# A change to a kernel

A Trainium2 kernel in Tile. Each change is traced through the code before it is run; then its result is given, and at the end why.

## The inputs

From the reference program:

~~~python
D_MODEL = 2048
BATCH = 1
SEQ = 512
DEPTH = 1
D_M = D_MODEL
N_M_HEADS = 8
M_V_DIM = D_M // N_M_HEADS
M_QK_DIM = M_V_DIM // 2
D_QK = N_M_HEADS * M_QK_DIM
D_G = D_MODEL
N_G_HEADS = 8
G_DIM = D_G // N_G_HEADS
D_MIX = D_M + D_G
CHUNK = 128
CONV_W = 4
EPS = 1e-6
COL_SIZES = (D_QK, D_QK, D_M, D_M, D_M, N_M_HEADS, N_M_HEADS, D_G, D_G, D_G)
D_IN = sum(COL_SIZES)
_first_inputs = first_inputs
_narrow_inputs = first_inputs
DEPTH_2 = 2
N_META = 16
D_MIX_2 = D_MODEL
CONV_W_2 = D_MIX_2 // 4
CONV_K = 31
HEAD_DIM = 64
N_HEADS = (D_MIX_2 // 2) // HEAD_DIM
N_KV = 4
GROUP = N_HEADS // N_KV
ATT_W = N_HEADS * HEAD_DIM
KV_W = N_KV * HEAD_DIM
WINDOW = 128
BLOCK = 128
ROT_DIM = HEAD_DIM // 4
ROPE_THETA = 500000.0
LRU_W = D_MIX_2 // 4
LRU_HEADS = 8
LRU_HEAD_DIM = LRU_W // LRU_HEADS
LRU_CONV_K = 4
LRU_C = 8.0
IN_WIDTHS = (CONV_W_2, CONV_W_2, CONV_W_2,
             ATT_W, KV_W, KV_W, ATT_W,
             LRU_W, LRU_W)
IN_TOTAL = sum(IN_WIDTHS)
LN_EPS = 1e-5
def setup_inputs(seed=0):
    out = dict(first_inputs(seed))
    for name, value in second_inputs(seed + 1).items():
        if name != "x":
            out[name + "_2"] = value
    return out
def setup_inputs(seed=0):
    import zlib
    import numpy as np
    out = dict(_drawn_inputs(seed))
    spreads = {}
    factors = {'ln_in_g_2': 2.855,
     'conv_dw_b_2': 8.0,
     'conv_ln_g_2': 52.567,
     'conv_ln_b_2': 53.044,
     'conv_pw_b_2': 38.531,
     'attn_sinks_2': 47.819,
     'lru_conv_b_2': 7.919,
     'lru_ba_2': 196.26,
     'lru_bx_2': 64.0,
     'ln_in_b_2': 3.76}
    for name, (base, spread) in spreads.items():
        noise = np.random.default_rng([zlib.crc32(name.encode()), seed]).standard_normal(out[name].shape)
        drawn = base * np.exp(spread * noise) if base else spread * noise
        out[name] = __import__('jax').numpy.asarray(drawn.astype(out[name].dtype))
    for name, factor in factors.items():
        out[name] = (out[name] * factor).astype(out[name].dtype)
    return out
~~~

## The kernel

This version passes the check below. Parts that the changes do not touch are left out, as marked.

~~~python
import numpy as np
from contextlib import ExitStack
import concourse.bass as bass
import concourse.tile as tile
from concourse import mybir
from concourse._compat import with_exitstack
from concourse.masks import make_identity
F32 = mybir.dt.float32
F32R = mybir.dt.float32r
I32 = mybir.dt.int32
BF16 = mybir.dt.bfloat16
AF = mybir.ActivationFunctionType
ALU = mybir.AluOpType
AX = mybir.AxisListType
PSUM = bass.MemoryType.PSUM
DRAM = bass.MemoryType.DRAM
P = 128
D = 2048
KT = D // P
S = 512
NCH = S // P
NH = 8
NEG = -1e30
META = 16
L2 = S + META
SLOT = L2 + 2
HALF = L2 // 2
PO = 512 - HALF
NSLOT = 64
ADD, SUB, MUL, MAXOP, MINOP = ALU.add, ALU.subtract, ALU.mult, ALU.max, ALU.min
class Ctx:
    pass
def copy_hi_lo(nc, hi, lo, src):
    a = nc.scalar.copy(hi, src)
    b = nc.vector.tensor_tensor(lo, src, hi.bitcast(F32), op=SUB)
    return a, b
def rsqrt_newton(nc, y, x, tmp, seed):
    nc.vector.tensor_scalar(seed, x.bitcast(I32), -0.5, 1597463007.0, MUL, ADD)
    cur = seed.bitcast(F32)
    for _ in range(3):
        nc.vector.scalar_tensor_tensor(tmp, cur, -0.5, cur, MUL, MUL)
        nc.vector.tensor_tensor(tmp, tmp, x, op=MUL)
        nc.vector.scalar_tensor_tensor(y, tmp, 1.5, cur, ADD, MUL)
        cur = y
def log1p_of_unit(nc, out, e, pool, shape, tag):
    d = pool.tile(shape, F32, tag=tag, name="l1d")
    t = pool.tile(shape, F32, tag=tag, name="l1t")
    nc.vector.tensor_scalar(d, e, 2.0, None, ADD)
    nc.vector.reciprocal(d, d)
    nc.vector.tensor_tensor(t, e, d, op=MUL)
    nc.vector.tensor_tensor(d, t, t, op=MUL)
    nc.vector.tensor_scalar(out, d, 2.0 / 15.0, 2.0 / 13.0, MUL, ADD)
    for n in (11, 9, 7, 5, 3, 1):
        nc.vector.tensor_tensor(out, out, d, op=MUL)
        nc.vector.tensor_scalar(out, out, 2.0 / n, None, ADD)
    nc.vector.tensor_tensor(out, out, t, op=MUL)
class Net:
    def __init__(self, ctx, tc, a):
        self.ctx, self.tc, self.nc, self.a = ctx, tc, tc.nc, a
        nc = self.nc
        self.share, self.turn = False, 0
        self.params, self.raw = {}, [None] * KT
        pool = lambda name, bufs, **k: ctx.enter_context(tc.tile_pool(name=name, bufs=bufs, **k))
        self.const = pool("const", 1)
        self.big = pool("big", NSLOT)
        self.wraw = pool("wraw", 3)
        self.whi = pool("whi", 2)
        self.wlo = pool("wlo", 2)
        self.tiny = pool("tiny", 2)
        self.pacc = pool("pacc", 2, space=PSUM)
        self.psm = pool("psm", 4, space=PSUM)
        self.dram = pool("dram", 1, space=DRAM)
        self.ident = self.const.tile([P, P], F32, name="ident")
        make_identity(nc, self.ident)
        self.ones = self.const.tile([P, P], F32, name="ones")
        nc.vector.memset(self.ones, 1.0)
    def slot(self, n=L2, dt=F32, name="slot"):
        return self.big.tile([P, n], dt, tag="big", name=name)
    def acc(self):
        return self.pacc.tile([P, 1024], F32, tag="acc", name="acc")
    def bank(self, name="sm"):
        return self.psm.tile([P, 512], F32, tag="sm", name=name)
    def after(self, ins, other):
        self.tc.add_manual_dep(ins.ins, other.ins.name, mybir.DependencyInfo(mybir.DependencyClass.NoSync, mybir.DependencyReason.DATA),
                               reason="slots in order")
    def weights(self, view):
        nc = self.nc
        views = view if isinstance(view, list) else [view]
        shape = [P] + [len(views)] * (len(views) > 1) + list(views[0].shape[1:])
        raw = self.wraw.tile(shape, F32, tag="raw", name="raw")
        for i, v in enumerate(views):
            nc.sync.dma_start(raw[:, i] if len(views) > 1 else raw, v)
        hi = self.whi.tile(shape, F32R, tag="hi", name="whi")
        lo = self.wlo.tile(shape, F32R, tag="lo", name="wlo")
        nc.scalar.copy(hi, raw)
        self.turn = (self.turn + 1) % 2
        eng = nc.gpsimd if self.share and self.turn else nc.vector
        eng.tensor_tensor(lo, raw, hi.bitcast(F32), op=SUB)
        return hi, lo
    def mm3(self, outs, wh, wl, xh, xl, first, last):
        mm = self.nc.tensor.matmul
        for o, s in outs:
            mm(o, wh, xh[:, s], start=first, stop=False)
        for o, s in outs:
            mm(o, wh, xl[:, s], start=False, stop=False)
        for o, s in outs:
            mm(o, wl, xh[:, s], start=False, stop=last)
    def stack(self, name, parts, pool=None, rows=None):
        nc = self.nc
        n = sum(int(np.prod(p.shape)) // P for p in parts)
        if rows is None:
            rows = self.const.tile([P, P], F32, tag="stackrows", name=name + "_rows")
        at = 0
        for p in parts:
            k = int(np.prod(p.shape)) // P
            src = p
            if len(p.shape) == 2:
                src = p.rearrange("a b -> (a b)")
            nc.gpsimd.dma_start(rows[at:at + k, :], src.rearrange("(k p) -> k p", p=P))
            at += k
        ps = self.bank()
        nc.tensor.transpose(ps[:, :n], rows[:n, :], self.ident[:n, :n])
        out = (pool or self.const).tile([P, n], F32, name=name)
        nc.vector.tensor_copy(out, ps[:, :n])
        return out
    def bcast_rows(self, cols, n, ps):
        for c in range(n):
            self.nc.tensor.matmul(ps[:, c * P:(c + 1) * P], cols[:, c:c + 1].to_broadcast([P, P]), self.ident,
                                  start=True, stop=True)
        return ps[:, :n * P]
    def block1(self):
        nc, a, tc = self.nc, self.a, self.tc
        with ExitStack() as ctx:
            pool = lambda name, bufs, **k: ctx.enter_context(tc.tile_pool(name=name, bufs=bufs, **k))
# ... lines 135 to 138 left out
            self.xT = self.dram.tile([KT, P, S], F32, name="xT")
# ... lines 140 to 147 left out
            self.cb = self.const.tile([P, KT], F32, name="cb")
            nc.vector.tensor_scalar(self.cb, cb, 0.5, None, MUL)
            self.mw4 = self.const.tile([P, KT], F32, name="mw4")
# ... lines 151 to 156 left out
    def load_x(self):
        nc, a = self.nc, self.a
        x = a["x"].rearrange("o t d -> (o t) d")
        ss = self.cst1.tile([P, NCH, 4], F32, name="ss")
# ... lines 161 to 168 left out
        for j in range(4):
            xt = [xts[j, c] for c in range(NCH)]
            for c, t in enumerate(xt):
                junk = self.w2k.tile([P, S], F32, tag="w2k", name="junk")
# ... lines 173 to 188 left out
        self.ss = ss
    def norm_x(self):
        nc = self.nc
        ms = self.cst1.tile([P, NCH], F32, name="ms")
        nc.vector.tensor_reduce(ms, self.ss, AX.X, ADD)
        nc.vector.tensor_scalar(ms, ms, 1.0 / D, 1e-6, MUL, ADD)
        r, tmp, seed = (self.cst1.tile([P, NCH], dt, name=n) for n, dt in (("r", F32), ("rt", F32), ("ri", I32)))
# ... lines 196 to 198 left out
        for k in range(KT):
            xs = self.w2k.tile([P, S], F32, tag="w2k", name="xs")
# ... lines 201 to 204 left out
    def proj1(self, col):
        w = self.a["w_in"][:, col:col + 256].rearrange("(k p) c -> p k c", p=P)
        ps = self.acc()
        for kc in range(KT // 4):
            wh, wl = self.ahead.pop(0) if self.ahead else self.weights(w[:, kc * 4:kc * 4 + 4, :])
            for k4 in range(4):
                k = kc * 4 + k4
                for j in range(2):
                    self.mm3([(ps[:, j * S:(j + 1) * S], slice(0, S))], wh[:, k4, j * P:(j + 1) * P],
                             wl[:, k4, j * P:(j + 1) * P], self.Xh[k], self.Xl[k], k == 0, k == KT - 1)
        return ps
    def proj1_tok(self, col):
        mm = self.nc.tensor.matmul
        w = self.a["w_in"][:, col:col + 256].rearrange("(k p) c -> p k c", p=P)
        ps = self.acc()
# ... lines 220 to 231 left out
    def gates1(self):
        nc, a, c1 = self.nc, self.a, self.cst1
        G = 40
        raw = self.wraw.tile([P, KT, G], F32, tag="raw", name="graw")
        nc.gpsimd.memset(raw, 0.0)
        w = a["w_in"].rearrange("(k p) c -> p k c", p=P)
        for at, col in ((0, 8192), (32, 8200)):
            nc.gpsimd.dma_start(raw[:, :, at:at + NH], w[:, :, col:col + NH])
        wh = self.whi.tile([P, KT, G], F32R, tag="hi", name="ghi")
        wl = self.wlo.tile([P, KT, G], F32R, tag="lo", name="glo")
        copy_hi_lo(nc, wh, wl, raw)
        ps = self.bank("gps")
        for k in range(KT):
            self.mm3([(ps[:G, :], slice(0, S))], wh[:, k, :], wl[:, k, :], self.Xh[k], self.Xl[k], k == 0, k == KT - 1)
        bi = c1.tile([NH, 1], F32, name="bi")
        bf = c1.tile([NH, 1], F32, name="bf")
        nc.gpsimd.dma_start(bi, a["b_igate"].rearrange("(h o) -> h o", o=1))
        nc.gpsimd.dma_start(bf, a["b_fgate"].rearrange("(h o) -> h o", o=1))
        tmp = lambda n: self.w2k.tile([NH, S], F32, tag="w2k", name=n)
# ... lines 251 to 256 left out
        nc.scalar.activation(e, e, AF.Exp, scale=-1.0)
# ... lines 258 to 260 left out
        one = self.ones[:NH, 0:1]
# ... lines 262 to 264 left out
        self.Mrow = c1.tile([NH, S], F32, name="Mrow")
        m = c1.tile([NH, NCH + 1], F32, name="m")
        nc.vector.memset(m, 0.0)
        sf = c1.tile([NH, NCH], F32, name="sf")
        for c in range(NCH):
            s = slice(c * P, (c + 1) * P)
            L = slice((c + 1) * P - 1, (c + 1) * P)
# ... lines 272 to 281 left out
        ps = self.bank("g4ps")
# ... lines 283 to 285 left out
        self.ga = c1.tile([P, NCH, NH], F32, name="ga")
        nc.vector.tensor_copy(self.ga, pv[:, :, 0:NH])
        self.gx = c1.tile([P, 3, NCH, NH], F32, name="gx")
        for i in range(3):
            nc.scalar.activation(self.gx[:, i], pv[:, :, 32 * (i + 1):32 * (i + 1) + NH], AF.Exp)
        dg = c1.tile([NH, NH, NCH], F32, name="dg")
        nc.vector.tensor_tensor(dg, sf[:, None, :].to_broadcast([NH, NH, NCH]),
                                self.ident[:NH, :NH, None].to_broadcast([NH, NH, NCH]), op=MUL)
        ps = self.bank("sfps")
        nc.tensor.matmul(ps[:, :NH * NCH], self.ones[:NH, :], dg.rearrange("p h c -> p (h c)"), start=True, stop=True)
        self.sfb = c1.tile([P, NH, NCH], F32, name="sfb")
        nc.vector.tensor_copy(self.sfb.rearrange("p h c -> p (h c)"), ps[:, :NH * NCH])
        self.negI = c1.tile([NH, NH], F32, name="negI")
        nc.vector.tensor_scalar(self.negI, self.ident[:NH, :NH], -1.0, None, MUL)
        self.cmask = c1.tile([P, P], F32, name="cmask")
# ... lines 301 to 303 left out
    def conv_silu(self, ps, ch, scale, rb=None):
        nc = self.nc
        if rb is not None:
            t = self.w2k.tile([P, S], F32, tag="w2k", name="psr")
# ... lines 308 to 310 left out
        acc = self.w2k.tile([P, S], F32, tag="w2k", name="cacc")
# ... lines 312 to 321 left out
    def mlstm_all(self):
        nc = self.nc
        for pair in range(NH // 2):
# ... lines 325 to 332 left out
            for j in range(2):
                h = pair * 2 + j
                vps = self.proj1_tok(2048 + h * 256)
                va = self.w4k.tile([P, NCH, 257], F32, tag="w4k", name="va")
# ... lines 337 to 345 left out
                for i in range(2):
                    z = zps[:, i * S:(i + 1) * S]
                    th = self.w2k.tile([P, S], F32, tag="w2k", name="thz")
# ... lines 349 to 353 left out
    def mlstm_head(self, h, q, k, va, y):
        nc = self.nc
        mm = nc.tensor.matmul
        w2k = lambda n: self.w2k.tile([P, S], F32, tag="w2k", name=n)
# ... lines 358 to 363 left out
        E = w2k("E")
# ... lines 365 to 372 left out
        kw = self.sm1.tile([P, NCH - 1, P], F32, tag="kw", name="kw", bufs=1)
        for c in range(NCH - 1):
            nc.scalar.activation(kw[:, c], kps[:, C4[c]], AF.Copy, scale=self.gx[:, 2, c, h:h + 1])
        num = self.w4k.tile([P, NCH, 257], F32, tag="w4k", name="num")
        C = None
        for c in range(NCH):
# ... lines 379 to 382 left out
            else:
                ips = self.bank("ips")
                mm(ips[:, :257], q[:, C4[c]], C, start=True, stop=True)
                t2 = self.sm1.tile([P, 257], F32, tag="t2", name="t2")
                nc.scalar.activation(t2, ips[:, :257], AF.Copy, scale=self.gx[:, 0, c, h:h + 1])
                nc.vector.tensor_tensor(num[:, c], nps[:, :257], t2, op=ADD)
            if c < NCH - 1:
                dps = self.bank("dps")
                mm(dps[:, :257], kw[:, c], va[:, c], start=True, stop=True)
                Cn = self.sm1.tile([P, 257], F32, tag="C", name="C")
# ... lines 393 to 396 left out
                C = Cn
        t4 = lambda n, dt=F32: self.tiny.tile([P, NCH], dt, tag=n, name=n)
# ... lines 399 to 403 left out
        for c in range(NCH):
            junk = self.sm1.tile([P, 256], BF16, tag="junk", name="junk", bufs=1)
# ... lines 406 to 417 left out
    def sgu_all(self):
        nc, a = self.nc, self.a
        mm = nc.tensor.matmul
        for h in range(NH):
            ws = self.sm1.tile([P, P], F32, tag="ws", name="ws", bufs=1)
# ... lines 423 to 427 left out
            wsT = self.sm1.tile([P, P], F32, tag="wsT", name="wsT", bufs=1)
            nc.vector.tensor_scalar(wsT, wps[:, :P], 0.5, None, MUL)
            mm(wps[:, P:2 * P], self.ones, wsT, start=True, stop=True)
            bs = self.sm1.tile([P, P], F32, tag="bs", name="bs", bufs=1)
            nc.gpsimd.dma_start(bs, a["b_spatial"][h:h + 1, :].to_broadcast([P, P]))
            nc.vector.tensor_scalar(bs, bs, 0.5, None, MUL)
            add = self.sm1.tile([P, 2, P], F32, tag="add", name="add", bufs=1)
# ... lines 435 to 438 left out
            vg = self.w4k.tile([P, NCH, 256], F32, tag="w4k", name="vg")
            nc.scalar.activation(vg, vps.rearrange("p (c v) -> p c v", c=NCH), AF.Gelu_apprx_tanh)
            bn = self.tiny.tile([P, NCH, 6], F32, tag="bn", name="bn")
            mv = self.tiny.tile([P, NCH, 2], F32, tag="mv", name="mv")
# ... lines 443 to 445 left out
            t4 = lambda n, dt=F32: self.tiny.tile([P, NCH], dt, tag=n, name=n)
# ... lines 447 to 457 left out
            for i in range(2):
# ... lines 459 to 461 left out
                sv = self.w2k.tile([P, S], F32, tag="w2k", name="sv")
# ... lines 463 to 467 left out
            for i in range(2):
                z = zps[:, i * S:(i + 1) * S]
                th = self.w2k.tile([P, S], F32, tag="w2k", name="thz")
# ... lines 471 to 474 left out
    def out1(self):
        nc, a = self.nc, self.a
        zs = []
        sums = [self.slot(S, name="sum%d" % i) for i in range(3)]
        cb = self.slot(S, name="cb")
        CG = 4
        def split(k):
            yh, yl = self.slot(S, F32R, "yh"), self.slot(S, F32R, "yl")
            copy_hi_lo(nc, yh, yl, self.y[k])
            return yh, yl
        ahead = []
        for at in range(0, KT, CG):
# ... lines 487 to 515 left out
            for j in range(CG):
# ... lines 517 to 529 left out
                sq, sq2 = (self.w2k.tile([P, S], F32, tag="w2k", name=n) for n in ("sq", "sq2"))
# ... lines 531 to 537 left out
        st = self.token_sums(sums, self.chunks(0, S))
        n = NCH
        t = lambda nm, dt=F32: self.tiny.tile([P, n], dt, tag=nm, name=nm)
# ... lines 541 to 551 left out
        for row, col, meta in ((self.A, A, 1.0), (self.B, B, 0.0)):
            nc.gpsimd.memset(row[:, :META], meta)
            self.token_bcast(row[:, META:], col, self.chunks(0, S))
    def raw_split(self, i, z, g, b, t0):
        nc = self.nc
        h, lo = self.slot(SLOT, F32R, "rh"), self.slot(SLOT, F32R, "rl")
        ts = slice(t0, L2)
        c = slice(i, i + 1)
        nc.scalar.activation(h[:, ts], z, AF.Copy, scale=g[:, c])
        nc.vector.scalar_tensor_tensor(lo[:, ts], z, g[:, c], h[:, ts].bitcast(F32), MUL, SUB)
        parts = [(slice(L2, L2 + 1), g[:, c]), (slice(L2 + 1, L2 + 2), b[:, c])]
        if t0:
            parts.append((slice(0, t0), self.meta[:, i]))
        for s, src in parts:
            nc.gpsimd.tensor_copy(h[:, s], src)
            nc.gpsimd.tensor_tensor(lo[:, s], src, h[:, s].bitcast(F32), op=SUB)
        self.raw[i] = (h, lo)
# ... lines 569 to 576 left out
        h, lo = self.slot(L2, F32R, "Hh"), self.slot(L2, F32R, "Hl")
# ... lines 578 to 581 left out
    def taken(self, ps):
        t = self.slot(SLOT, name="xr")
        self.nc.scalar.copy(t, ps)
        return t
    def from_raw(self, t):
        nc = self.nc
        x = t[:, :L2]
        nc.vector.tensor_tensor(x, x, self.A, op=MUL)
        nc.vector.scalar_tensor_tensor(x, self.B, t[:, L2:L2 + 1], x, MUL, ADD)
        nc.vector.tensor_scalar(x, x, t[:, L2 + 1:], None, ADD)
        return x
    def chunks(self, t0, t1):
        return [(s, min(s + P, t1)) for s in range(t0, t1, P)]
    def token_sums(self, sums, chunks):
        nc = self.nc
        n, m = len(chunks), len(sums)
        ps = self.bank("stps")
        st = self.tiny.tile([P, m, n], F32, tag="st%d" % (m * n), name="st")
        full = sum(e - s == P for s, e in chunks)
        if full < n:
            nc.vector.memset(st[:, :, full:], 0.0)
        for i, t in enumerate(sums):
            for c, (s, e) in enumerate(chunks):
                nc.tensor.matmul(ps[:e - s, i * n + c:i * n + c + 1], t[:, s:e], self.ones[:, 0:1], start=True, stop=True)
        pv = ps[:, :m * n].rearrange("p (m n) -> p m n", m=m)
        nc.vector.tensor_scalar(st[:, :, :full], pv[:, :, :full], 1.0 / D, None, MUL)
        if full < n:
            e = chunks[-1][1] - chunks[-1][0]
            nc.vector.tensor_scalar(st[:e, :, full:], pv[:e, :, full:], 1.0 / D, None, MUL)
        return st
    def variance(self, v, mean, meansq):
        nc = self.nc
        nc.vector.tensor_tensor(v, mean, mean, op=MUL)
        nc.vector.tensor_tensor(v, meansq, v, op=SUB)
        nc.vector.tensor_scalar(v, v, 0.0, None, MAXOP)
    def token_bcast(self, out, col, chunks):
        nc = self.nc
        for b in range(0, len(chunks), NCH):
            part = chunks[b:b + NCH]
            ps = self.bank("bcps")
            at = part[0][0]
            for c, (s, e) in enumerate(part):
                nc.tensor.matmul(ps[:, s - at:e - at], col[:e - s, b + c:b + c + 1].to_broadcast([e - s, P]),
                                 self.ident[:e - s, :e - s], start=True, stop=True)
            w = part[-1][1] - at
            nc.scalar.copy(out[:, at:at + w], ps[:, :w])
    def meta_norm(self):
        nc, a = self.nc, self.a
        t = self.w4k.tile([META, D // 2], F32, tag="w4k", name="mt0")
        t2 = self.w4k.tile([META, D // 2], F32, tag="w4k", name="mt1")
        bn = self.tiny.tile([META, 4, 6], F32, tag="bn", name="mbn")
        mv = self.tiny.tile([META, 2], F32, tag="mv", name="mmv")
# ... lines 634 to 638 left out
        q = lambda nm, dt=F32: self.tiny.tile([META, 1], dt, tag=nm, name=nm)
        var, r = q("ssq"), q("r4")
        nc.vector.tensor_scalar(var, mv[:, 1:2], 1e-5, None, ADD)
        rsqrt_newton(nc, r, var, q("t4"), q("s4", I32))
        ps = self.bank("mtps")
        for i, x in enumerate((t, t2)):
            nc.vector.tensor_scalar(x, x, mv[:, 0:1], r, SUB, MUL)
            for j in range(KT // 2):
                k = i * KT // 2 + j
                nc.tensor.transpose(ps[:, k * META:(k + 1) * META], x[:, j * P:(j + 1) * P], self.ident[:META, :META])
        self.meta = self.const.tile([P, KT, META], F32, name="meta")
        for k in range(KT):
            nc.vector.tensor_scalar(self.meta[:, k], ps[:, k * META:(k + 1) * META], self.lng[:, k:k + 1], None, MUL)
    def block2(self):
        nc, a, tc = self.nc, self.a, self.tc
        with ExitStack() as ctx:
            pool = lambda name, bufs, **k: ctx.enter_context(tc.tile_pool(name=name, bufs=bufs, **k))
            self.c2 = pool("c2", 1)
            self.w2 = pool("w2", 4)
            self.sp = pool("sp", 4)
            self.kab = pool("kab", 2)
            self.s2 = pool("s2", 2)
            c2 = self.c2
            self.cos = c2.tile([P, L2], F32, name="cos")
            self.sin = c2.tile([P, L2], F32, name="sin")
            nc.gpsimd.dma_start(self.cos, a["c_cos"])
            nc.gpsimd.dma_start(self.sin, a["c_sin"])
            self.band = c2.tile([P, 2 * P], F32, name="band")
            nc.gpsimd.memset(self.band, 0.0)
            nc.gpsimd.affine_select(out=self.band, in_=self.band, compare_op=ALU.is_gt, fill=NEG, base=0,
                                    pattern=[[1, 2 * P]], channel_multiplier=-1)
            nc.gpsimd.affine_select(out=self.band, in_=self.band, compare_op=ALU.is_ge, fill=NEG, base=P,
                                    pattern=[[-1, 2 * P]], channel_multiplier=1)
            self.mband = c2.tile([META, META], F32, name="mband")
# ... lines 673 to 675 left out
            self.own = c2.tile([P, NH], F32, name="own")
# ... lines 677 to 681 left out
            self.rep = c2.tile([META, NH, META], F32, name="rep")
# ... lines 683 to 685 left out
    def proj2(self, l, name, col, rows, xh, xl, t0=0, t1=L2, nc_=1):
        nk = rows // P
        w = self.a[name][l][:, col:col + nc_ * P].rearrange("(k p) c -> p k c", p=P)
        n, h = t1 - t0, (t1 - t0) // 4 * 2
        outs, views = [], []
        for _ in range(nc_):
            ps = self.acc()
            if n > 512:
                outs.append([(ps[:, 512 - h:512], slice(t0, t0 + h)), (ps[:, 512:512 + n - h], slice(t0 + h, t1))])
                views.append(ps[:, 512 - h:512 + n - h])
            else:
                outs.append([(ps[:, :n], slice(t0, t1))])
                views.append(ps[:, :n])
        kk = 8 // nc_
        for kc in range(0, nk, kk):
            wh, wl = self.weights(w[:, kc:kc + kk, :])
            for k8 in range(kk):
                k = kc + k8
                for j in range(nc_):
                    cs = slice(j * P, (j + 1) * P)
                    self.mm3(outs[j], wh[:, k8, cs], wl[:, k8, cs], xh[k], xl[k], k == 0, k == nk - 1)
        return views[0] if nc_ == 1 else views
    def inproj2(self, l, col, t0=0):
        return self.proj2(l, "w_in_2", col, D, self.Hh, self.Hl, t0)
    def W2(self, name="w2"):
        return self.w2.tile([P, L2], F32, tag="w2", name=name)
    def layer_params(self, l):
        nc, a = self.nc, self.a
        A = lambda n: a[n + "_2"][l]
# ... lines 715 to 719 left out
        at = 0
# ... lines 721 to 725 left out
        t = lambda n, w: self.const.tile([P, w], F32, name="%s%d" % (n, l))
# ... lines 727 to 730 left out
        q = lambda n: self.tiny.tile([P, 4], F32, tag=n, name=n)
        ab, e, lp = q("lab"), q("le"), q("llp")
        nc.scalar.activation(ab, p["lam"], AF.Abs)
        nc.scalar.activation(e, ab, AF.Exp, scale=-1.0)
        log1p_of_unit(nc, lp, e, self.tiny, [P, 4], "l1p")
        nc.vector.tensor_scalar(ab, p["lam"], -1.0, 0.0, MUL, MAXOP)
        nc.vector.tensor_tensor(lp, lp, ab, op=ADD)
# ... lines 738 to 748 left out
        self.share = True
# ... lines 750 to 794 left out
        self.share = False
        (self.out2_last if last else self.out2)(l)
    def gate(self, i, ps, t0):
        nc = self.nc
        th = self.W2("gth")[:, t0:L2]
        nc.scalar.activation(th, ps, AF.Tanh, scale=0.5)
        nc.vector.scalar_tensor_tensor(th, th, 1.0, ps, ADD, MUL)
        nc.gpsimd.tensor_tensor(self.y[i][:, t0:], self.y[i][:, t0:], th, op=MUL)
    def values(self, vs):
# ... lines 804 to 806 left out
        for i, vf in enumerate(vs):
            ps, pm = self.bank("vtps"), self.bank("vmps")
            for n in range(NCH):
                nc.tensor.transpose(ps[:, n * P:(n + 1) * P], vf[:, META + n * P:META + (n + 1) * P], self.ident)
            vt = self.slot(S, name="vt")
            nc.vector.tensor_copy(vt, ps)
            self.vt.append(vt)
            nc.tensor.transpose(pm[:META, :P], vf[:, :META], self.ident)
            nc.vector.tensor_copy(vm[:, i * P:(i + 1) * P], pm[:META, :P])
        self.vmeta = []
        for g in range(2):
            ps = self.bank("vrps")
            nc.tensor.matmul(ps[:, :P], self.rep.rearrange("k h q -> k (h q)"), vm[:, g * P:(g + 1) * P],
                             start=True, stop=True)
            t = self.slot(S, name="vmeta")
            nc.vector.tensor_tensor(
                t.rearrange("p (j r d) -> p j r d", j=2, r=4),
                ps[:, :P].rearrange("p (j d) -> p j d", j=2)[:, :, None, :].to_broadcast([P, 2, 4, 64]),
                self.own.rearrange("p (j r) -> p j r", j=2)[:, :, :, None].to_broadcast([P, 2, 4, 64]), op=MUL)
            self.vmeta.append(t)
    def rotary(self, ps, t0, name="q"):
        nc = self.nc
        t, sh = self.W2("rt")[:, t0:L2], self.W2("rs")[:, t0:L2]
        mask = [8 + i if i < 8 else i - 8 if i < 16 else i for i in range(32)]
        nc.vector.stream_shuffle(sh, ps, mask)
        nc.vector.tensor_tensor(t, ps, self.cos[:, t0:], op=MUL)
        nc.gpsimd.tensor_tensor(sh, sh, self.sin[:, t0:], op=MUL)
        q = self.slot(name=name)
        nc.gpsimd.tensor_tensor(q[:, t0:], t, sh, op=ADD)
        return q
    def keys(self, ps):
        nc = self.nc
        k = self.rotary(ps, 0, "k")
        self.ab = []
        for s in range(2):
            ab = self.kab.tile([P, 2, L2], F32, tag="kab", name="ab")
            src = k[64 * s:64 * s + 64, :]
            nc.gpsimd.memset(ab[64:, 0], 0.0)
            nc.gpsimd.memset(ab[:64, 1], 0.0)
            nc.scalar.copy(ab[:64, 0], src)
            nc.scalar.copy(ab[64:, 1], src)
            self.ab.append(ab)
    def attend(self, g, qs, last, others):
        nc = self.nc
        mm = nc.tensor.matmul
        ys = [self.slot(name="yatt") for _ in range(4)]
        for n in ([] if last else [-1]) + list(range(NCH)):
            nq = META if n < 0 else P
            c0 = 0 if n < 0 else META + n * P
            ps = self.attend_block(g, qs, n)
            for p in range(4):
                (nc.vector.tensor_copy if p % 2 else nc.scalar.copy)(ys[p][:, c0:c0 + nq], ps[:, p * P:p * P + nq])
            if n >= 0:
                next(others, None)
        self.y[4 + 4 * g:8 + 4 * g] = ys
    def attend_block(self, g, qs, n):
        nc = self.nc
        mm = nc.tensor.matmul
        meta = n < 0
        nq = META if meta else P
        qc = slice(0, META) if meta else slice(META + n * P, META + (n + 1) * P)
        nb = 0 if meta else P if n == 0 else 2 * P
        k0 = META + max(n - 1, 0) * P
        t8 = lambda nm: self.s2.tile([P, NH], F32, tag=nm, name=nm)[:nq]
        smp = self.bank("smp")
        for p in range(4):
            mm(smp[:nq, p * 32:(p + 1) * 32].rearrange("q (a k) -> q a k", a=2), qs[p][:, qc],
               self.ab[p // 2][:, :, 0:META], start=True, stop=True)
        sm3 = smp[:nq, :P].rearrange("q (h k) -> q h k", h=NH)
        pm = self.s2.tile([P, NH, META], F32, tag="pm", name="pm")[:nq]
        if meta:
            nc.vector.tensor_tensor(pm, sm3, self.mband[:, None, :].to_broadcast([META, NH, META]), op=ADD)
            sm3 = pm
        mx = t8("mx")
        nc.vector.tensor_reduce(mx, sm3, AX.X, MAXOP)
        nc.vector.tensor_tensor(mx, mx, self.pc["sink8"][:nq, g * NH:(g + 1) * NH], op=MAXOP)
        ss = []
        if not meta:
            mb = t8("mb")
            for p in range(4):
                ps = self.bank("sb")
                mm(ps[:, :2 * nb].rearrange("q (a k) -> q a k", a=2), qs[p][:, qc],
                   self.ab[p // 2][:, :, k0:k0 + nb], start=True, stop=True)
                s = self.sp.tile([P, L2], F32, tag="s", name="s")[:, :S]
                for i in range(2):
                    nc.vector.tensor_tensor_reduce(
                        out=s[:, i * nb:(i + 1) * nb], in0=ps[:, i * nb:(i + 1) * nb], in1=self.band[:, 2 * P - nb:],
                        scale=1.0, scalar=-3e38, op0=ADD, op1=MAXOP, accum_out=mb[:, 2 * p + i:2 * p + i + 1])
                ss.append(s)
            nc.vector.tensor_tensor(mx, mx, mb, op=MAXOP)
        nm, es, den = t8("nm"), t8("es"), t8("den8")
        nc.vector.tensor_scalar(nm, mx, -0.125, None, MUL)
        nc.vector.tensor_tensor(es, nm, self.pc["sink"][:nq, g * NH:(g + 1) * NH], op=ADD)
        nc.scalar.activation(es, es, AF.Exp)
        nc.vector.tensor_tensor(pm, sm3, mx[:, :, None].to_broadcast([nq, NH, META]), op=SUB)
        nc.scalar.activation(pm, pm, AF.Exp, scale=0.125)
        nc.vector.tensor_reduce(den, pm, AX.X, ADD)
        nc.vector.tensor_tensor(den, den, es, op=ADD)
        if not meta:
            sb = t8("sb8")
            for p in range(4):
                for i in range(2):
                    h = 2 * p + i
                    nc.scalar.activation(ss[p][:, i * nb:(i + 1) * nb], ss[p][:, i * nb:(i + 1) * nb], AF.Exp,
                                         scale=0.125, bias=nm[:, h:h + 1], accum_out=sb[:, h:h + 1])
            nc.vector.tensor_tensor(den, den, sb, op=ADD)
        nc.vector.reciprocal(den, den)
        nc.vector.tensor_scalar(den, den, 0.5, None, MUL)
        scale = lambda t, h0, h1: nc.gpsimd.tensor_tensor(
            t, t, den[:, h0:h1, None].to_broadcast([nq, h1 - h0, t.shape[2]]), op=MUL)
        scale(pm, 0, NH)
        tp = self.bank("ptm")
        nc.tensor.transpose(tp[:, :nq], pm.rearrange("q h k -> q (h k)"), self.ident[:nq, :nq])
        ptm = self.s2.tile([P, P], F32, tag="ptm", name="ptm")
        nc.vector.tensor_copy(ptm[:, :nq], tp[:, :nq])
        aps = self.bank("att")
        sk = dict(skip_group_check=True)
        for p in range(4):
            mm(aps[:, p * P:p * P + nq], self.vmeta[g][:, p * P:(p + 1) * P], ptm[:, :nq], start=p == 0, stop=meta, **sk)
        if meta:
            return aps
        for p in range(4):
            if p % 2:
                for i in range(2):
                    nc.scalar.activation(ss[p][:, i * nb:(i + 1) * nb], ss[p][:, i * nb:(i + 1) * nb], AF.Copy,
                                         scale=den[:, 2 * p + i:2 * p + i + 1])
            else:
                scale(ss[p][:, :2 * nb].rearrange("q (h k) -> q h k", h=2), 2 * p, 2 * p + 2)
        nh = nb // P
        for s in range(2):
            for i in range(2):
# ... lines 938 to 942 left out
                pt = self.sp.tile([P, S], F32, tag="pt", name="pt", bufs=2)
# ... lines 944 to 950 left out
    def lru_in(self, l, i, ps):
        nc, pc = self.nc, self.pc
        x = self.slot(name="lx")
        w = lambda j: pc["lcw"][:, 4 * j + i:4 * j + i + 1]
        nc.vector.tensor_scalar(x, ps, w(3), pc["lcb"][:, i:i + 1], MUL, ADD)
        for j in (2, 1, 0):
            s = 3 - j
            nc.vector.scalar_tensor_tensor(x[:, s:], ps[:, :L2 - s], w(j), x[:, s:], MUL, ADD)
        return x
    def lru_tile(self, l, i, x):
# ... lines 961 to 963 left out
        for n in ("lru_wa_2", "lru_wx_2"):
            bd = self.s2.tile([P, P], F32, tag="bd" + n, name="bd", bufs=1)
# ... lines 966 to 970 left out
        for ps, hs in out[0]:
            nc.scalar.activation(r[:, hs], ps, AF.Relu, scale=-1.0, bias=self.pc["ban"][:, i:i + 1])
            nc.scalar.activation(t[:, hs], ps, AF.Abs, bias=col("ba"))
        nc.scalar.activation(r, r, AF.Exp, scale=-1.0)
        nc.scalar.activation(t, t, AF.Tanh, scale=0.5)
        nc.vector.scalar_tensor_tensor(r, t, 1.0, r, ADD, MUL)
        for ps, hs in out[1]:
            nc.scalar.activation(t[:, hs], ps, AF.Tanh, scale=0.5, bias=col("bx"))
        nc.vector.scalar_tensor_tensor(x, t, 1.0, x, ADD, MUL)
        nc.scalar.activation(A, r, AF.Exp, scale=self.pc["cln"][:, i:i + 1])
        nc.scalar.activation(r, r, AF.Tanh, scale=self.pc["clp"][:, i:i + 1])
# ... lines 982 to 985 left out
    def lru_end(self, tiles):
        nc = self.nc
        for A, w, x in tiles:
            s = nc.scalar.activation(w, w, AF.Sqrt)
            self.after(s, self.last)
        for i, (A, w, x) in enumerate(tiles):
            nc.vector.scalar_tensor_tensor(x, x, 0.25, w, MUL, MUL)
            nc.vector.tensor_tensor_scan(w, A, x, 0.0, MUL, ADD)
            self.y[12 + i] = w
    def conv31(self, i, gps, vps):
        nc = self.nc
        th = self.slot(name="cth")
        nc.scalar.activation(th, gps, AF.Tanh, scale=0.5)
        nc.vector.scalar_tensor_tensor(th, th, 1.0, vps, ADD, MUL)
        c = self.slot(name="conv")
        nc.vector.tensor_scalar(c, th, self.pc["dw"][:, 30, i:i + 1], self.pc["dwb"][:, i:i + 1], MUL, ADD)
        for j in range(29, -1, -1):
            s = 30 - j
            nc.vector.scalar_tensor_tensor(c[:, s:], th[:, :L2 - s], self.pc["dw"][:, j, i:i + 1], c[:, s:], MUL, ADD)
        return c
    def halves(self, w, t):
        out = []
        for hs in (slice(0, HALF), slice(HALF, L2)):
            ps = self.bank("half")[:, :HALF]
            self.nc.tensor.matmul(ps, w, t[:, hs], start=True, stop=True)
            out.append((ps, hs))
        return out
    def conv_norm(self, cs, parts):
# ... lines 1014 to 1029 left out
        for ps, hs in self.halves(self.ones, q):
# ... lines 1031 to 1034 left out
        hs, ls = [], []
        for i, c in enumerate(cs):
# ... lines 1037 to 1042 left out
            copy_hi_lo(nc, h, lo, c)
            hs.append(h)
            ls.append(lo)
        parts += [hs, ls]
    def pointwise(self, l, hs, ls, last):
        nc, a, pc = self.nc, self.a, self.pc
        t0 = META if last else 0
        for ct in range(2):
            wh, wl = self.weights(a["conv_pw_w_2"][l][:, ct * 256:(ct + 1) * 256].rearrange("(k p) c -> p k c", p=P))
            for j in range(2):
                i = 2 * ct + j
                ps = self.acc()
                if last:
                    outs, view = [(ps[:, 0:S], slice(META, L2))], ps[:, 0:S]
                else:
                    outs = [(ps[:, PO:512], slice(0, HALF)), (ps[:, 512:512 + HALF], slice(HALF, L2))]
                    view = ps[:, PO:PO + L2]
                for k in range(4):
                    self.mm3(outs, wh[:, k, j * P:(j + 1) * P], wl[:, k, j * P:(j + 1) * P], hs[k], ls[k], k == 0, k == 3)
                self.y[i] = self.slot(name="yc")
                nc.scalar.activation(self.y[i][:, t0:], view, AF.Identity, scale=0.5, bias=pc["pwb"][:, i:i + 1])
    def split_y(self, ts):
        nc = self.nc
        yh, yl, prev = [], [], None
        for k in range(KT):
            h = self.slot(L2, F32R, "y2h")
            lo = self.slot(L2, F32R, "y2l") if k < KT - 1 else self.sp.tile([P, L2], F32R, tag="s", name="y2l")
            first, then = copy_hi_lo(nc, h[:, ts], lo[:, ts], self.y[k][:, ts])
            if prev is not None:
                self.after(first, prev)
            prev = then
            yh.append(h)
            yl.append(lo)
        self.y = None
        return yh, yl
    def out2(self, l):
        nc, pc = self.nc, self.pc
        alpha = 4.0 ** 0.25
        yh, yl = self.split_y(slice(0, L2))
        sums = self.kab.tile([P, 2, L2], F32, tag="kab", name="sums")
        cab = self.kab.tile([P, 2, L2], F32, tag="kab", name="cab")
        for i in range(KT):
            ps = self.proj2(l, "w_out_2", i * P, D, yh, yl)
            t = self.W2("zt")
            nc.vector.scalar_tensor_tensor(t, self.Hh[i].bitcast(F32), alpha, ps, MUL, ADD)
            z = self.W2("z2")
            nc.vector.scalar_tensor_tensor(z, self.Hl[i].bitcast(F32), alpha, t, MUL, ADD)
            if i == 0:
                for ps, hs in self.halves(self.ones, z):
                    nc.vector.tensor_scalar(cab[:, 0, hs], ps, 1.0 / P, None, MUL)
            nc.vector.tensor_tensor(z, z, cab[:, 0], op=SUB)
            if i == 0:
                nc.gpsimd.tensor_copy(sums[:, 0], z)
                nc.scalar.activation(sums[:, 1], z, AF.Square)
            else:
                add = nc.gpsimd if i < KT - 1 else nc.vector
                add.tensor_tensor(sums[:, 0], sums[:, 0], z, op=ADD)
                nc.scalar.activation(t, z, AF.Square)
                add.tensor_tensor(sums[:, 1], sums[:, 1], t, op=ADD)
            self.raw_split(i, z, pc["pg"], pc["pb"], 0)
        ch = self.chunks(0, L2)
        st = self.token_sums([sums[:, 0], sums[:, 1]], ch)
        q = lambda nm, dt=F32: self.tiny.tile([P, len(ch)], dt, tag=nm + "5", name=nm)
        v, A, B = q("ov"), q("oA"), q("oB")
        self.variance(v, st[:, 0], st[:, 1])
        nc.vector.tensor_scalar(v, v, 1e-5, None, ADD)
        rsqrt_newton(nc, A, v, q("t4"), q("s4", I32))
        nc.vector.scalar_tensor_tensor(B, st[:, 0], -1.0, A, MUL, MUL)
        self.A, self.B = self.slot(name="A"), self.slot(name="B")
        self.token_bcast(self.A, A, ch)
        self.token_bcast(self.B, B, ch)
    def out2_last(self, l):
        nc, a = self.nc, self.a
        mm = nc.tensor.matmul
        alpha = 4.0 ** 0.25
        yh, yl = self.split_y(slice(META, L2))
        z = [[None] * 4 for _ in range(NCH)]
        for j in range(4):
            hs = []
            for q in range(4):
                h = self.W2("ht")[:, :S]
                i = 4 * j + q
                (nc.gpsimd if q % 2 else nc.vector).tensor_tensor(
                    h, self.Hh[i][:, META:].bitcast(F32), self.Hl[i][:, META:].bitcast(F32), op=ADD)
                hs.append(h)
            for c in range(NCH):
                ps = self.bank("htps")
                for q in range(4):
                    nc.tensor.transpose(ps[:, q * P:(q + 1) * P], hs[q][:, c * P:(c + 1) * P], self.ident)
                z[c][j] = self.slot(S, name="zt")
                if c % 2:
# ... lines 1134 to 1137 left out
        for j in range(4):
            for t, n in ((g, "ln_post_g_2"), (b, "ln_post_b_2")):
                row = self.slot(S, name="row")
                nc.gpsimd.dma_start(row, a[n][l:l + 1, j * S:(j + 1) * S].to_broadcast([P, S]))
                t.append(row)
        bn = self.s2.tile([P, NCH, 4, 6], F32, tag="fbn", name="fbn", bufs=1)
        for j, cs in ((0, (0, 1, 2, 3)), (1, (0, 1, 2, 3)), (2, (0, 1, 2, 3)), (3, (0, 1)), (3, (2, 3))):
# ... lines 1145 to 1164 left out
    def out_tokens(self, cs, z, bn, g, b):
        nc, out = self.nc, self.a["out"]
        n = len(cs)
        t = lambda nm, dt=F32: self.tiny.tile([P, n], dt, tag=nm + "f", name=nm)
        mv = self.tiny.tile([P, n, 2], F32, tag="mvf", name="mvf")
# ... lines 1170 to 1187 left out
def tile_net(ctx, tc, args, stage=99):
    net = Net(ctx, tc, args)
    net.block1()
    net.block2()
def _tables():
    half = 8
    inv = (np.float32(500000.0) ** (-np.arange(half, dtype=np.float32) / np.float32(half))).astype(np.float32)
    ang = np.arange(L2, dtype=np.float32)[:, None] * inv[None, :]
    c, s = np.cos(ang).T, np.sin(ang).T
    cos, sin = np.ones((64, L2), np.float32), np.zeros((64, L2), np.float32)
    cos[:half], cos[half:2 * half] = c, c
    sin[:half], sin[half:2 * half] = -s, s
    return {"c_cos": np.concatenate([cos, cos]), "c_sin": np.concatenate([sin, sin])}
_INS = ["x", "norm_w", "w_in", "conv_w", "conv_b", "b_igate", "b_fgate", "mlstm_norm_w", "sgu_norm_w", "sgu_norm_b",
# ... lines 1202 to 1205 left out
def kernel(**inputs):
# ... lines 1207 to 1212 left out
    for n, v in values.items():
        arrays[f"in_{n}_dram"] = v
        args[n] = nc.dram_tensor(f"in_{n}_dram", v.shape, mybir.dt.from_np(v.dtype), kind="ExternalInput").ap()
    args["out"] = nc.dram_tensor("out_0_dram", (1, S, D), F32, kind="ExternalOutput").ap()
# ... lines 1217 to 1221 left out
~~~

## The check

Each version is built for the chip and then run in the instruction-level simulator with its race detector on. The run must end, and the outputs must be finite and agree with the reference within bounds. A version can fail by a data race, a semaphore race, a deadlock, NaN or inf, wrong values, a read of memory that it has not written, or a refusal by the build. The simulator fills memory that was never written with NaN and refuses most reads of bytes that still belong to an earlier tile. Tile gives a tile its slot at its first write; tiles of one tag take their slots in the order in which the code first writes them, while other ready work may be reordered; a deadlock over slots is found when the kernel is built.

## Change 1, to the kernel above

~~~diff
--- before.py
+++ after.py
@@ -58,7 +58,7 @@
     def __init__(self, ctx, tc, a):
         self.ctx, self.tc, self.nc, self.a = ctx, tc, tc.nc, a
         nc = self.nc
-        self.share, self.turn = False, 0
+        self.share, self.turn, self.third, self.wmore = False, 0, 0, None
         self.params, self.raw = {}, [None] * KT
         pool = lambda name, bufs, **k: ctx.enter_context(tc.tile_pool(name=name, bufs=bufs, **k))
         self.const = pool("const", 1)
@@ -90,8 +90,13 @@
         raw = self.wraw.tile(shape, F32, tag="raw", name="raw")
         for i, v in enumerate(views):
             nc.sync.dma_start(raw[:, i] if len(views) > 1 else raw, v)
-        hi = self.whi.tile(shape, F32R, tag="hi", name="whi")
-        lo = self.wlo.tile(shape, F32R, tag="lo", name="wlo")
+        whi, wlo = self.whi, self.wlo
+        if self.wmore is not None:
+            self.third = (self.third + 1) % 3
+            if self.third == 0:
+                whi = wlo = self.wmore
+        hi = whi.tile(shape, F32R, tag="hi", name="whi")
+        lo = wlo.tile(shape, F32R, tag="lo", name="wlo")
         nc.scalar.copy(hi, raw)
         self.turn = (self.turn + 1) % 2
         eng = nc.gpsimd if self.share and self.turn else nc.vector
@@ -655,8 +660,8 @@
             pool = lambda name, bufs, **k: ctx.enter_context(tc.tile_pool(name=name, bufs=bufs, **k))
             self.c2 = pool("c2", 1)
             self.w2 = pool("w2", 4)
+            self.wmore = pool("wmore", 1)
             self.sp = pool("sp", 4)
-            self.kab = pool("kab", 2)
             self.s2 = pool("s2", 2)
             c2 = self.c2
             self.cos = c2.tile([P, L2], F32, name="cos")
@@ -836,16 +841,16 @@
         return q
     def keys(self, ps):
         nc = self.nc
-        k = self.rotary(ps, 0, "k")
-        self.ab = []
+        k, x = self.rotary(ps, 0, "k"), self.slot(name="kx")
+        for i in range(2):
+            nc.scalar.copy(x[64 - 64 * i:128 - 64 * i, :], k[64 * i:64 * i + 64, :])
+        self.k = k, x
+        self.kmeta = self.s2.tile([P, 2, 2, META], F32, tag="kmeta", name="kmeta", bufs=1)
+        nc.gpsimd.memset(self.kmeta, 0.0)
         for s in range(2):
-            ab = self.kab.tile([P, 2, L2], F32, tag="kab", name="ab")
-            src = k[64 * s:64 * s + 64, :]
-            nc.gpsimd.memset(ab[64:, 0], 0.0)
-            nc.gpsimd.memset(ab[:64, 1], 0.0)
-            nc.scalar.copy(ab[:64, 0], src)
-            nc.scalar.copy(ab[64:, 1], src)
-            self.ab.append(ab)
+            for i in range(2):
+                h = slice(64 * i, 64 * i + 64)
+                nc.gpsimd.tensor_copy(self.kmeta[h, s, i], self.k[s ^ i][h, :META])
     def attend(self, g, qs, last, others):
         nc = self.nc
         mm = nc.tensor.matmul
@@ -871,7 +876,7 @@
         smp = self.bank("smp")
         for p in range(4):
             mm(smp[:nq, p * 32:(p + 1) * 32].rearrange("q (a k) -> q a k", a=2), qs[p][:, qc],
-               self.ab[p // 2][:, :, 0:META], start=True, stop=True)
+               self.kmeta[:, p // 2], start=True, stop=True)
         sm3 = smp[:nq, :P].rearrange("q (h k) -> q h k", h=NH)
         pm = self.s2.tile([P, NH, META], F32, tag="pm", name="pm")[:nq]
         if meta:
@@ -885,8 +890,9 @@
             mb = t8("mb")
             for p in range(4):
                 ps = self.bank("sb")
-                mm(ps[:, :2 * nb].rearrange("q (a k) -> q a k", a=2), qs[p][:, qc],
-                   self.ab[p // 2][:, :, k0:k0 + nb], start=True, stop=True)
+                for i in range(2):
+                    h = slice(64 * i, 64 * i + 64)
+                    mm(ps[:, i * nb:(i + 1) * nb], qs[p][h, qc], self.k[p // 2 ^ i][h, k0:k0 + nb], start=True, stop=True)
                 s = self.sp.tile([P, L2], F32, tag="s", name="s")[:, :S]
                 for i in range(2):
                     nc.vector.tensor_tensor_reduce(
@@ -1079,8 +1085,7 @@
         nc, pc = self.nc, self.pc
         alpha = 4.0 ** 0.25
         yh, yl = self.split_y(slice(0, L2))
-        sums = self.kab.tile([P, 2, L2], F32, tag="kab", name="sums")
-        cab = self.kab.tile([P, 2, L2], F32, tag="kab", name="cab")
+        s1, s2, cab = (self.sp.tile([P, L2], F32, tag="s", name=n) for n in ("sum1", "sum2", "cab"))
         for i in range(KT):
             ps = self.proj2(l, "w_out_2", i * P, D, yh, yl)
             t = self.W2("zt")
@@ -1089,19 +1094,19 @@
             nc.vector.scalar_tensor_tensor(z, self.Hl[i].bitcast(F32), alpha, t, MUL, ADD)
             if i == 0:
                 for ps, hs in self.halves(self.ones, z):
-                    nc.vector.tensor_scalar(cab[:, 0, hs], ps, 1.0 / P, None, MUL)
-            nc.vector.tensor_tensor(z, z, cab[:, 0], op=SUB)
+                    nc.vector.tensor_scalar(cab[:, hs], ps, 1.0 / P, None, MUL)
+            nc.vector.tensor_tensor(z, z, cab, op=SUB)
             if i == 0:
-                nc.gpsimd.tensor_copy(sums[:, 0], z)
-                nc.scalar.activation(sums[:, 1], z, AF.Square)
+                nc.gpsimd.tensor_copy(s1, z)
+                nc.scalar.activation(s2, z, AF.Square)
             else:
                 add = nc.gpsimd if i < KT - 1 else nc.vector
-                add.tensor_tensor(sums[:, 0], sums[:, 0], z, op=ADD)
+                add.tensor_tensor(s1, s1, z, op=ADD)
                 nc.scalar.activation(t, z, AF.Square)
-                add.tensor_tensor(sums[:, 1], sums[:, 1], t, op=ADD)
+                add.tensor_tensor(s2, s2, t, op=ADD)
             self.raw_split(i, z, pc["pg"], pc["pb"], 0)
         ch = self.chunks(0, L2)
-        st = self.token_sums([sums[:, 0], sums[:, 1]], ch)
+        st = self.token_sums([s1, s2], ch)
         q = lambda nm, dt=F32: self.tiny.tile([P, len(ch)], dt, tag=nm + "5", name=nm)
         v, A, B = q("ov"), q("oA"), q("oB")
         self.variance(v, st[:, 0], st[:, 1])
~~~

### Trace

1. The hunks, in order.
- `__init__`: adds the counters `third` and `wmore = None`.
- `weights`: every third call in block 2 takes `hi` and `lo` from `self.wmore`, tags "hi" and "lo".
- `block2`: adds pool `wmore` (1 buffer) and removes pool `kab` (2 buffers).
- `keys`: drops the zero-padded `ab` tiles. Adds slot `x` (tag "big") holding `k` with its partition halves swapped, `self.k = k, x`, and `kmeta` [P, 2, 2, 16] in `s2` with `bufs=1`.
- `attend_block`, meta scores: the moving operand becomes `self.kmeta[:, p // 2]`.
- `attend_block`, band scores: one 128-row matmul becomes two 64-row matmuls into one `self.bank("sb")` tile.
- `out2`: `s1`, `s2`, `cab` come from pool `sp`, tag "s", in place of two `kab` tiles, and the uses are renamed.

2. `weights`. `third` runs 1, 2, 0, 1, 2, 0, so calls 3, 6, 9 and so on use `wmore`. Its two tags have one slot each. Call 6 writes `hi` only after the matmuls that read the `hi` of call 3, and those come earlier in the code and do not depend on call 6. In `proj2` each pair is consumed within the `kc` trip that made it, so the slot frees before it is wanted again. `wmore` stays `None` through block 1, where `self.ahead` holds weights early, so that path is unchanged.

3. SBUF space, bytes per partition. A weight tile in `proj2` is [P, 8, 128] or [P, 4, 256] fp32, 4096 bytes, and the one in `pointwise` is [P, 4, 256], also 4096. `wmore` adds 2 x 4096 = 8192. `kab` gave back 2 x 2 x 528 x 4 = 8448. `kmeta` adds 2 x 2 x 16 x 4 = 256. The net is 8192 + 256 - 8448 = 0. The block 2 footprint does not grow.

4. The swap in `keys`. For i = 0, `x[64:128]` receives `k[0:64]`. For i = 1, `x[0:64]` receives `k[64:128]`. All 128 partitions and all 528 columns of `x` are written. `rotary(ps, 0, "k")` writes `q[:, 0:]`, all of `k`. Each copy has one SBUF input and one output, both 64 partitions starting at 0 or 64, on ScalarE. So `x` is fully defined before its first read.

5. `kmeta`. The memset zeroes the whole tile, then four GpSimd copies follow, SBUF to SBUF on equal partitions:
- s=0, i=0: `k[0:64]`, kv head 0, into the lower half.
- s=0, i=1: `x[64:128]` = `k[0:64]`, head 0, into the upper half.
- s=1, i=0: `x[0:64]` = `k[64:128]`, head 1, lower half.
- s=1, i=1: `k[64:128]`, head 1, upper half.

This equals the old `ab[s][:, i, 0:META]`: head s in half i, zeros in the other half. The memset and the copies write the same tile, so Tile tracks the write-after-write. The operand `self.kmeta[:, p // 2]` is [128, 2, 16], matching the output view [nq, 2, 16]. These four matmuls all use 128 rows, one row tile. With `bufs=1` the next `keys` call waits for the last meta matmul of the previous group. The call order lies in `layer`, which is left out.

6. Indices of the band matmuls. Python binds `//` tighter than `^`, so `p // 2 ^ i` is `(p // 2) ^ i`. For p = 0: i=0 reads `k[0:64]`, i=1 reads `x[64:128]`, both head 0. For p = 3: i=0 reads `x[0:64]`, i=1 reads `k[64:128]`, both head 1. Both operands of each matmul are sliced by the same `h`, so they start on the same partition. For n = 0, nb = 128 and k0 = 16: columns 16..144, outputs 0..128 and 128..256. For n = 3, nb = 256 and k0 = 272: columns 272..528, outputs 0..256 and 256..512. All are in bounds, and the arithmetic equals the old zero-padded product.

7. Written-bits. Both matmuls carry `start=True, stop=True`. The second clears the bank's bits, but the Trainium skill, "PSUM — Partial Sum Buffer", states that the clear touches bits and leaves data. Nothing accumulates on columns 0..nb afterwards, so the first result survives for the `tensor_tensor_reduce`.

8. Can the two band matmuls write the bank together? The lines are `ps = self.bank("sb")` once per p, then
`mm(ps[:, i * nb:(i + 1) * nb], qs[p][h, qc], self.k[p // 2 ^ i][h, k0:k0 + nb], start=True, stop=True)`.
The tile is [P, 512] fp32, 2048 bytes per partition, exactly one bank. For i = 0 the operands start at partition 0 with 64 rows. For i = 1 they start at partition 64. The Trainium skill, "TensorE: Matmul & The Clock Gate", states that the start partition of the operands picks the row tile and that matmuls on distinct row groups run concurrently, starting about 4 ns apart. Both outputs cover partitions 0..127, so all four quadrants of the same bank.

The PSUM page of the Trainium skill states that different row tiles may not touch one bank at the same time, that software must synchronise them, and that disjoint columns do not avoid a collision. Matmuls start and end in program order, but that does not stop overlap. Tile gives two TensorE instructions queue order only. Between i = 0 and i = 1 there is no read of `ps` by another engine, no `self.after`, and no second `self.bank` call. The two writes are unordered accesses to one bank. The first occurrence is layer 0, g = 0, n = 0, p = 0, since n = -1 skips the band. The old code had one 128-row matmul here and no such pair.

9. Tag "s" in `out2`, four slots. `split_y` takes one for `y2l` at k = 15, held through all 16 projections. `cab`, `s1`, `s2` take the other three, first written at i = 0 in that order. Four live tiles fill four slots. The attention `s` tiles are dead by then. `cab[:, hs]` is written over 0..264 and 264..528 before `z - cab`. `s1` and `s2` are written whole at i = 0 before the adds. The count is exact, with no cycle.

10. Tag "big", 64 slots. `k` now lives through the whole of `attend`, and `x` is a further slot. During attention `Hh` and `Hl`, `vt`, `vmeta`, four `qs` and four `ys` also live there. The full count needs `layer`, which is left out, so a slot deadlock at build can be neither shown nor excluded. `self.ab` and `self.kab` have no remaining use in the printed lines. The tail of `attend_block` is left out.

11. Weighing. Space, indices, initialisation and the "s" slots all close. The "big" count stays open as a possible build deadlock, resting on unseen lines. The pair of row-tile matmuls into one `sb` bank follows from printed lines alone and occurs on every schedule. The forecast is that the build succeeds and the race detector stops at the first band-score pair with a PSUM bank conflict.

Verdict before the run: it fails with a data race (chance of passing: 10 in 100).

### Result

The version failed with a data race.

~~~text
PsumBankConflict: PSUM bank conflict (core 0): PE WRITE(sb_15288) and the earlier PE WRITE(sb_15288) both use PSUM bank 4, partitions 0-31, and nothing orders them: the earlier instruction is PE instruction #10090 and engine PE is only synchronized with PE instructions through #10076. PSUM collision: two Tensor Engine matmuls from different row tiles (stationary operands at SBUF partitions 0 and 64, tiling mode 64x128) write the same PSUM bank quadrant (partitions 0-127 and 0-127) without ordering. The PE array runs different row tiles of one tiling mode concurrently; on trn2 this is NRT error 1004 (PSUM_COLLISION) at 4 or more fp32 columns per matmul and silently wrong sums at 1-2 columns.
Prior Instruction I-15289 :  PE Matmult out=[dt.float32@sb_15288_set:[[512, 128], [1, 128]]] in=[dt.float32@k_14615_set+16:[[528, 64], [1, 128]], dt.float32@q_14740_set+16:[[528, 64], [1, 128]]] start_tensor_calc=True stop_tensor_calc=True tile_size=(64, 128) tile_position=(0, 0) 
Current Instruction I-15290 :  PE Matmult out=[dt.float32@sb_15288_set+128:[[512, 128], [1, 128]]] in=[dt.float32@kx_14617_set+33808:[[528, 64], [1, 128]], dt.float32@q_14740_set+33808:[[528, 64], [1, 128]]] start_tensor_calc=True stop_tensor_calc=True tile_size=(64, 128) tile_position=(64, 0)  update:S[PE_49]+=2
~~~

## Trying a fix

Step 8 of the trace names this fault: I-15289 (operands from partition 0) and I-15290 (from partition 64) are the i = 0 and i = 1 band matmuls, both in bank 4 through `sb_15288`. Each row tile needs its own `self.bank("sb")` tile.

~~~diff
--- before.py
+++ after.py
@@ -890,12 +890,11 @@
             mb = t8("mb")
             for p in range(4):
-                ps = self.bank("sb")
+                s = self.sp.tile([P, L2], F32, tag="s", name="s")[:, :S]
                 for i in range(2):
                     h = slice(64 * i, 64 * i + 64)
-                    mm(ps[:, i * nb:(i + 1) * nb], qs[p][h, qc], self.k[p // 2 ^ i][h, k0:k0 + nb], start=True, stop=True)
-                s = self.sp.tile([P, L2], F32, tag="s", name="s")[:, :S]
-                for i in range(2):
+                    ps = self.bank("sb")
+                    mm(ps[:, :nb], qs[p][h, qc], self.k[p // 2 ^ i][h, k0:k0 + nb], start=True, stop=True)
                     nc.vector.tensor_tensor_reduce(
-                        out=s[:, i * nb:(i + 1) * nb], in0=ps[:, i * nb:(i + 1) * nb], in1=self.band[:, 2 * P - nb:],
+                        out=s[:, i * nb:(i + 1) * nb], in0=ps[:, :nb], in1=self.band[:, 2 * P - nb:],
                         scale=1.0, scalar=-3e38, op0=ADD, op1=MAXOP, accum_out=mb[:, 2 * p + i:2 * p + i + 1])
                 ss.append(s)
~~~

Live tiles never share a bank, and a reused slot waits for its VectorE reduce, which follows the earlier matmul, so row tiles stay ordered. Each `sb` tile is reduced before the next is written in code order, so beside `smp` one bank suffices. Tag "sm" gains four tiles per block but needs no more slots; SBUF is unchanged. The remaining risk is a hidden fault in `out2` or later, which the first run never reached. Chance of passing: 88 in 100.

The patched version passed the check.

The pass confirms that separate `sb` tiles close the conflict, and that no second fault follows in the simulator; the patched version was not run on a chip. The patch cures the fault: the two row tiles may still run together, in different banks. It gives up bank room: eight `sb` tiles per band block instead of four pass through the four "sm" slots, each at most half filled. The printed code shows no other place to mend.

## Why change 1 failed

The rule that decides the case comes from the Trainium skill, "PSUM — Partial Sum Buffer": different row tiles must not access one bank at once, and software has to synchronise them. Before the change, the zero-padded `ab` allowed one 128-row matmul per `ps`, so no such pair existed.

A chip would be harmed: that page measures error 1004 at 4 or more fp32 columns, and these write 128 (not run on a chip).

The trace in hindsight. The forecast was right, and step 8 decided it. That the pair is the one of layer 0, g = 0 is likely, but rests on `layer`, which is left out, as do parts of steps 5 and 10. The doubt of step 10 over the "big" slots is settled: the build succeeded, and the patched version keeps `k` and `x` alive unchanged. Its pass in the simulator also agrees with steps 2, 3 and 9, though it tests none of them alone.

To carry over. When one 128-row matmul is split into matmuls whose operands start at different partitions, check which PSUM tile each writes: two row tiles of one tiling mode with only queue order between them need separate banks where their outputs share a 32-partition quadrant, even on disjoint columns.
